# A change to a kernel

A Trainium2 kernel in raw Bass. Each change is traced through the code before it is run; then its result is given, and at the end why.

## The inputs

From the reference program:

~~~python
D_MODEL = 1024
BATCH = 1
SEQ = 256
DEPTH = 1
NSA_WIDTH = D_MODEL // 2
POOL_WIDTH = D_MODEL // 4
SGU_WIDTH = D_MODEL // 4
MIX_WIDTH = NSA_WIDTH + POOL_WIDTH + SGU_WIDTH
NSA_HEADS = 8
NSA_KV_GROUPS = 2
HEADS_PER_GROUP = NSA_HEADS // NSA_KV_GROUPS
HEAD_DIM = NSA_WIDTH // NSA_HEADS
KV_WIDTH = NSA_KV_GROUPS * HEAD_DIM
GATE_WIDTH = NSA_HEADS * 3
CMP_STRIDE = 16
CMP_LEN = 2 * CMP_STRIDE
CMP_HIDDEN = 2 * HEAD_DIM
SEL_BLOCK = 64
SEL_TOPK = 16
N_LOCAL_SEL = 2
SEL_RATIO = SEL_BLOCK // CMP_STRIDE
SEL_AGG = (1.0, 2.0, 2.0, 2.0, 1.0)
FORCE_SCORE = 1e9
WINDOW = 512
Q_BLOCK = 128
REL_BUCKETS = 32
REL_MAX_DIST = 1024
POOL_WINDOWS = (2, 4, 8, 16)
POOL_GROUPS = len(POOL_WINDOWS)
POOL_CH = POOL_WIDTH // POOL_GROUPS
SGU_GROUPS = 4
SGU_CH = SGU_WIDTH // SGU_GROUPS
SGU_CHUNK = 128
IN_WIDTHS = (NSA_WIDTH, KV_WIDTH, KV_WIDTH, KV_WIDTH, KV_WIDTH, KV_WIDTH, KV_WIDTH,
             GATE_WIDTH, POOL_WIDTH, SGU_WIDTH, SGU_WIDTH)
MEM_LEN = 256
def setup_inputs(seed=0):
    out = dict(first_inputs(seed))
    for name, value in second_inputs(seed + 1).items():
        if name != "x":
            out[name + "_2"] = value
    return out
def setup_inputs(seed=0):
    import zlib
    import numpy as np
    out = dict(_drawn_inputs(seed))
    spreads = {}
    factors = {'cmp_b1': 8.0,
     'cmp_b2': 8.0,
     'sgu_norm_b': 8.0,
     'conv_b': 6.864,
     'mlstm_head_norm_w_2': 7.432}
    for name, (base, spread) in spreads.items():
        noise = np.random.default_rng([zlib.crc32(name.encode()), seed]).standard_normal(out[name].shape)
        drawn = base * np.exp(spread * noise) if base else spread * noise
        out[name] = __import__('jax').numpy.asarray(drawn.astype(out[name].dtype))
    for name, factor in factors.items():
        out[name] = (out[name] * factor).astype(out[name].dtype)
    return out
~~~

## The kernel

This version passes the check below. Parts that the changes do not touch are left out, as marked.

~~~python
from contextlib import ExitStack
import concourse.bass as bass
from concourse import mybir
F32 = mybir.dt.float32
F32R = mybir.dt.float32r
ALU = mybir.AluOpType
ACT = mybir.ActivationFunctionType
AX = mybir.AxisListType
P = 128
S = 256
META = 16
T = META + S
D = 1024
KT = D // P
HEADS, GROUPS, HD = 8, 2, 64
NCMP = 15
CSTRIDE = 16
CMP_FIRST = P // CSTRIDE - 1
FFN_TILES = 22
E_TILES = 16
GELU_HEAD = 1
MEM_HEADS = 4
# ... lines 23 to 28 stand in the diff
           ("pool", 2), ("mk", 8), ("sgu_mix", 0), ("pool_mix", 0), ("w_out", 8), ("mv", 4), ("mq", 8), ("mv2", 4),
           ("mo", 8), ("up", 44), ("down", 24), ("conv_in", 64), ("conv_out", 16), ("lgates", 1), ("lk", 8),
           ("lq", 8), ("lv", 16), ("oz", 32), ("lout", 16)]
CHUNK = {}
NCHUNKS = 0
for _name, _n in _LAYOUT:
    CHUNK[_name] = NCHUNKS
    NCHUNKS += _n
_TILES = dict(sgu_v=1, cmp=1, vsw=1, sgu_mix=1, pool_mix=2, mv=2, mv2=2, down=8, conv_out=8, lout=2)
TILE = {}
_t = 0
for _name, _n in _LAYOUT:
    TILE[_name] = _t
# ... lines 42 to 53 left out
NORM_X, NORM_MEM, NORM_MIX, NORM_X1, NORM_MEMOUT, NORM_X2, NORM_FFN, NORM_H0, NORM_H1, NORM_FINAL = range(10)
PRE_X, PRE_H1 = range(2)
RAW_X1, RAW_X2, RAW_H0, RAW_H1 = range(4)
ACT_MEM = 4
ACT_FFN = ACT_MEM + MEM_HEADS
# ... lines 59 to 65 stand in the diff
def span(k, w):
    return slice(k * w, (k + 1) * w) if isinstance(k, int) else bass.ds(k * w, w)
class Chain:
    def __init__(self, eng, sem):
        self.eng, self.sem, self.count = eng, sem, 0
        self.earlier = 0
    def begin_round(self, i, notes):
        self.earlier, self.body_end = notes * i, self.count + notes
    def end_rounds(self, rounds, notes):
        assert self.count == self.body_end
        self.earlier, self.count = 0, self.count + notes * (rounds - 1)
# ... lines 77 to 80 left out
    def wait(self):
        self.eng.wait_ge(self.sem, self.count + self.earlier)
    def link(self, ins):
        self.note(ins)
        self.wait()
def build(nc, weights, x_in, mem_in, meta_in, params, final_gain, rel_bias, onehot, out, bias_rows):
    with ExitStack() as ctx:
        def sb(name, shape, dt=F32):
            return ctx.enter_context(nc.sbuf_tensor(name, shape, dt))
        def sem(name):
            return ctx.enter_context(nc.semaphore(name))
# ... lines 92 to 96 left out
        XR = sb("XR", [P, KT, T])
# ... lines 98 to 101 left out
        AH = sb("AH", [P, E_TILES * T], F32R)
        AL = sb("AL", [P, E_TILES * T], F32R)
        cst = sb("cst", [P, NCOLS])
        ident = sb("ident", [P, P])
        ones_d = sb("ones_d", [P, P])
        ones_h = sb("ones_h", [P, P])
# ... lines 108 to 114 stand in the diff
        rb = sb("rb", [33, HEADS])
        sel = sb("sel", [LHEADS, LHEADS, P])
        small = sb("small", [P, 160])
        AR = sb("AR", [P, 12200])
        def col(name, i=0, w=1):
            return cst[:, COL[name] + i:COL[name] + i + w]
# ... lines 121 to 132 left out
        bias = ar(0, HEADS, S)
# ... lines 134 to 158 left out
        mv = ar(11532, 2, 2)
        rs2 = ar(11536, 2)
        mx4 = ar(11540, 4)
        sm4 = ar(11544, 4)
        rc4 = ar(11548, 4)
# ... lines 164 to 169 stand in the diff
        squares = [ar(at, 512) for at in (3072, 4608, 5120, 5632)]
        sqv = SQ[:, :, :].rearrange("p a b -> p (a b)")
# ... lines 172 to 194 left out
        lk = yv.rearrange("p (a b) -> p a b", a=KT)
# ... lines 196 to 218 left out
        acol = small[:, 0:12].rearrange("p (a b) -> p a b", a=3)
        ACC = [psum("acc0", 512), psum("acc1", 512)]
# ... lines 221 to 226 stand in the diff
            sem("rf_zero"), sem("sum_ready"), sem("cmp_hidden"), sem("cmp_copied"), sem("rest_pool"))
        rel_loaded = sem("rel_loaded")
        bias_stored, bias_loaded, out_stored = sem("bias_stored"), sem("bias_loaded"), sem("out_stored")
        weights_loaded = [sem(f"weights_loaded{s}") for s in range(SLOTS)]
        hi_ready, lo_ready, chunk_done = sem("hi_ready"), sem("lo_ready"), sem("chunk_done")
        evacuated = [sem("evacuated0"), sem("evacuated1")]
# ... lines 233 to 238 stand in the diff
        normed, normed_hi, normed_lo = sem("normed"), sem("normed_hi"), sem("normed_lo")
        mem_normed, mem_hi, mem_lo = sem("mem_normed"), sem("mem_hi"), sem("mem_lo")
        rstd_ready = sem("rstd_ready")
# ... lines 242 to 273 left out
        def wait_evacuated(eng, t, i=0):
            eng.wait_ge(evacuated[t % 2], t // 2 + 1 + 2 * i)
        def wait_chunk(eng, n, i=0):
            eng.wait_ge(chunk_done, n + 1 + 4 * i)
        def freed(ins, t):
            ins.then_inc(evacuated[t % 2], 1)
        def wait_y(eng, update):
            eng.wait_ge(y_ready, 7 * update + 7)
            wait_evacuated(eng, TILE[("w_out", "mo", "down")[update]] + KT - 1)
        def a_hi(k, w=S):
            return AH[:, span(k, w)]
# ... lines 285 to 291 stand in the diff
            return lambda k: part[:, (8 + k) * T + lo:(9 + k) * T]
        def l_out(part, k):
            if k < 8:
                return (XH if part is AH else XL)[:, k, 0:S]
# ... lines 296 to 302 left out
        def _(sp):
            sp.dma_start(rb[0:32, :], rel_bias).then_inc(rel_loaded, 16)
            sp.dma_start(hot[0:33, :], onehot).then_inc(rel_loaded, 16)
            for c in range(2):
                sp.dma_start(XR[:, 4 * c:4 * c + 4, META:T], x_in[:, 4 * c:4 * c + 4, :]).then_inc(x_loaded[c], 16)
# ... lines 308 to 330 left out
        def _(pool):
# ... lines 332 to 340 left out
            def sum_pairs(count, lo):
                for k in range(0, KT, 2):
                    pool.wait_ge(sq_ready, 8 * count + k + 2)
                    nc.gpsimd.tensor_tensor(SQ[:, k, lo:T], SQ[:, k, lo:T], SQ[:, k + 1, lo:T], ALU.add).then_inc(pair_summed, 1)
            def rest(pre, lo, h, l):
                for k in range(1, KT, 2):
                    pool.wait_ge(normed_hi, 8 * pre + k + 1)
                    nc.gpsimd.tensor_tensor(l(k), SQ[:, k, lo:T], h(k).bitcast(F32), ALU.subtract).then_inc(rest_pool, 1)
            nc.gpsimd.memset(ones_d[:, :], 1.0 / D).then_inc(consts_ready, 1)
            nc.gpsimd.memset(ones_h[:, :], 1.0 / 512).then_inc(consts_ready, 1)
# ... lines 351 to 361 stand in the diff
            pool.wait_ge(mem_sq, 1)
            for half in (4, 2, 1):
                ins = nc.gpsimd.tensor_tensor(KTm[:, 0:half, :], KTm[:, 0:half, :], KTm[:, half:2 * half, :], ALU.add)
# ... lines 365 to 373 left out
            nc.gpsimd.affine_select(out=sw, in_=sw, compare_op=ALU.is_ge, fill=0.0, base=0,
                                    pattern=[[0, 4], [1, P]], channel_multiplier=-1).then_inc(sgu_masked, 1)
# ... lines 376 to 412 left out
            with pool.Fori(0, E_TILES) as i:
                pool.wait_ge(c_conv, i + 1)
                nc.gpsimd.tensor_tensor(Yc, Yc, rstd[:, :], ALU.mult).then_inc(c_scaled, 1)
            sum_squares(lambda m: pool.wait_ge(sq_ready, SQ_H1 + m + 1), 0)
            rest(PRE_H1, 0, l_in(AH, 0), l_in(AL, 0))
            def l_mask(h):
                pool.wait_ge(l_decay, 2 * h + 1)
                for s, (keys, first, at) in enumerate(L_KEYS):
                    w = min(keys, S - first) if s else P - META
                    nc.gpsimd.affine_select(out=Dl[0:keys, at:at + w], in_=Dl[0:keys, at:at + w], compare_op=ALU.is_ge, fill=0.0,
                                            base=0 if s else META, pattern=[[1, w]], channel_multiplier=-1).then_inc(l_masked, 1)
            l_mask(0)
            for h in range(LHEADS):
# ... lines 426 to 428 left out
                nc.gpsimd.tensor_tensor(sqh[:, 0:2, :], sqh[:, 0:2, :], sqh[:, 2:4, :], ALU.add).then_inc(l_summed, 1)
# ... lines 430 to 432 left out
        def _(act):
            chain = Chain(act, act_steps)
            def hi(n, i=0):
# ... lines 436 to 438 left out
                nc.scalar.activation(w_hi[:, n % SLOTS, :], raw[:, n % SLOTS, :], ACT.Copy).then_inc(hi_ready, 1)
            def ahead(n, i=0):
                if n + AHEAD < NCHUNKS:
# ... lines 442 to 452 stand in the diff
            def wait_x(update, k):
                act.wait_ge(x_updated, KT // 2 * update + k // 2 + 1)
            def raw_to_hi(lo, u, gain):
                dst = raw_parts(lo)[0]
                for k in range(KT):
                    wait_x(u, k)
                    nc.scalar.activation(dst(k), XR[:, k, lo:T], ACT.Copy, scale=col(gain, k)).then_inc(raw_hi, 1)
            def square_x(lo, update):
                for k in range(0, KT, 2):
                    wait_x(update, k + 1)
                    nc.scalar.activation(SQ[:, k:k + 2, lo:T], XR[:, k:k + 2, lo:T], ACT.Square).then_inc(sq_ready, 2)
            def to_y(t, m, gain, n):
                if m == KT // 2:
                    load_root()
                if m == KT - 1:
                    wait_chunk(act, n)
                    nc.scalar.activation(SQ[:, m, META:T], acc(t)[:, 0:S], ACT.Square).then_inc(last_sq, 1)
                    freed(nc.scalar.activation(Y[:, m, META:T], acc(t)[:, 0:S], ACT.Copy, scale=col(gain, m)), t)
                else:
                    wait_chunk(act, n)
# ... lines 473 to 486 stand in the diff
                to_hi(PRE_X, META, raw_parts(META)[0], k)
            hi(3)
            act.wait_ge(bias_vec, 1)
            nc.scalar.activation(vec[0:HEADS, :], OB[0][0:HEADS, :], ACT.Copy).then_inc(bias_copied, 1)
            n, t = CHUNK["kc"], TILE["kc"]
            wait_chunk(act, n)
            for g in range(GROUPS):
                src = acc(t)[g * HD:(g + 1) * HD, 0:S]
# ... lines 495 to 507 left out
            act.wait_ge(stat_ready, NORM_MEM + 1)
            nc.scalar.activation(root_m[:, 0:S], PTB[:, 0:S], ACT.Sqrt, bias=eps_col).then_inc(root_ready, 1)
# ... lines 510 to 554 left out
            for h in range(HEADS):
# ... lines 556 to 559 left out
                for b in range(4):
                    lo, w = (P * b, P) if b < 2 else (S * (b - 1), S)
# ... lines 562 to 580 left out
                if h == 0:
                    act.wait_ge(mem_normed, 1)
                    nc.scalar.activation(MH[:, :, :], mem_raw, ACT.Copy).then_inc(mem_hi, 1)
                act.wait_ge(turned, h + 1)
                nc.scalar.activation(PTx[:, :, :], PTB[:, :].rearrange("p (b t) -> p b t", b=2)[:, :, 0:384],
                                     ACT.Copy).then_inc(copied, 1)
                fill_act(h)
            for j in range(2):
                wait_evacuated(act, TILE["pool_mix"])
                wait_evacuated(act, TILE["pool_mix"] + 1)
                nc.scalar.activation(a_hi(4 + j), t512[:, j * S:(j + 1) * S], ACT.Copy).then_inc(mix_hi, 1)
            for j in range(2):
                act.wait_ge(sgu_gated, 1)
                nc.scalar.activation(a_hi(6 + j), vg[:, j, :], ACT.Copy).then_inc(mix_hi, 1)
# ... lines 595 to 599 left out
            def v_act(name, q):
                n, t = CHUNK[name] + 2 * q, TILE[name] + q
                wait_chunk(act, n + 1)
                h = q + (2 if name == "mv2" else 0)
# ... lines 604 to 610 stand in the diff
            ahead(CHUNK["mv"] + 2)
# ... lines 612 to 618 stand in the diff
                    act.wait_ge(m_turned, h - 1)
                for b in range(2):
                    last = nc.scalar.activation(Em[:, h % 2, b, :], SC[:, (h % 2) * 512 + b * S:(h % 2) * 512 + (b + 1) * S],
                                                ACT.Exp, bias=small[:, 16 + 2 * h + b:17 + 2 * h + b],
# ... lines 623 to 626 left out
            def m_copy(h):
# ... lines 628 to 630 left out
                nc.scalar.activation(PTm[:, h % 2, :, :], PTB[:, (h % 2) * 512:(h % 2) * 512 + 512].rearrange("p (m t) -> p m t", m=2),
                                     ACT.Copy).then_inc(m_copied, 1)
            def m_hi(h):
                act.wait_ge(m_outs, h + 1)
                nc.scalar.activation(AH[:, 2 * h * S:(2 * h + 2) * S], OB[h % 2][:, :], ACT.Copy).then_inc(act_hi, 1)
# ... lines 636 to 656 left out
            for m in range(KT):
# ... lines 658 to 667 stand in the diff
                    n, t = CHUNK["up"] + 2 * p + v, TILE["up"] + 2 * p + v
                    ahead(n, i)
                    wait_evacuated(act, t, i)
                    nc.scalar.activation((Gt, Vt)[v][:, p % 2, :], Ut[:, v, :], ACT.Identity, bias=taps[:, span(p + 2 * i, 1), 4 * v + 3],
                                         scale=taps[:, span(p + 2 * i, 1), 4 * v + 2]).then_inc(f_init, 1)
# ... lines 673 to 677 left out
            def ffn_hidden(p, i, dst):
                act.wait_ge(act_ready, p + 1 + 2 * i)
                nc.scalar.activation(dst, Ft[:, p % 2, :], ACT.Copy).then_inc(act_hi, 1)
# ... lines 681 to 688 left out
            for m in range(KT):
                n, t = CHUNK["down"] + 3 * m, TILE["down"] + m
# ... lines 691 to 701 stand in the diff
                    ahead(n + c, i)
# ... lines 703 to 706 left out
                nc.scalar.activation(a_hi(i, T), Fc, ACT.Copy).then_inc(act_hi, 1)
            with act.Fori(0, E_TILES) as i:
                conv_act(i)
            for m in range(KT):
                n, t = CHUNK["conv_out"] + 2 * m, TILE["conv_out"] + m
                ahead(n)
                ahead(n + 1)
# ... lines 714 to 720 stand in the diff
                ahead(CHUNK["lk"] + m)
                to_hi(PRE_H1, 0, l_in(AH, 0), m)
            for m in range(KT):
                ahead(CHUNK["lq"] + m)
                if m == 0:
                    wait_evacuated(act, TILE["lgates"])
                    nc.scalar.activation(gx[0:36, :], gx[0:36, :], ACT.Identity, bias=col("gate_b")[0:36]).then_inc(g_raw, 1)
# ... lines 728 to 730 left out
                    nc.scalar.activation(gl[32:36, :], ge[32:36, :], ACT.Ln, bias=ones_1[32:36, 0:1]).then_inc(g_ln, 1)
            def decay(h):
# ... lines 733 to 737 left out
                for s, (keys, first, at) in enumerate(L_KEYS):
                    last = nc.scalar.activation(Dl[0:keys, at:at + S - first], PTB[0:keys, first:S], ACT.Exp,
                                                bias=acol[0:keys, s, h:h + 1])
# ... lines 741 to 784 left out
            def square_half(i):
# ... lines 786 to 789 left out
                src = acc(TILE["lout"] + i)[:, :] if i < 2 else SC[:, span(i - 2, 512)]
# ... lines 791 to 796 left out
            for b in range(2):
                chain.link(square_half(2 + b))
                act.wait_ge(half_based, 1)
                nc.scalar.activation(small[:, 46 + b:47 + b], small[:, 42 + b:43 + b], ACT.Sqrt, bias=small[:, 44 + b:45 + b],
                                     scale=1.0 / D).then_inc(final_root, 1)
            for b in range(2):
                act.wait_ge(final_rstd, b + 1)
# ... lines 804 to 819 stand in the diff
                for _ in range(products):
                    nc.tensor.matmul(SC[:, 0:P], ones_d[:, :], ident[:, :], start=True, stop=True)
            def begin(n, t, first, i=0):
# ... lines 823 to 834 stand in the diff
                    nc.tensor.matmul(acc(t)[:, 0:w], wh, xh(k), start=(k0 == 0 and k == order[0]), stop=False)
                    nc.tensor.matmul(acc(t)[:, 0:w], wh, xl(k), start=False, stop=False)
                    last = nc.tensor.matmul(acc(t)[:, 0:w], wl, xh(k), start=False, stop=(k0 + nk == total and k == order[-1]))
                last.then_inc(chunk_done, 1)
# ... lines 839 to 841 left out
            def pair_tokens(n, t, xh, xl, between=None):
                begin(n + 1, t, True)
# ... lines 844 to 856 stand in the diff
            def xl(k):
                return XL[:, k, META:T]
            def xha(k):
                return XH[:, k, :]
            def xla(k):
# ... lines 862 to 872 stand in the diff
            pair_tokens(CHUNK["vsw"], TILE["vsw"], xh, xl)
            chunk(CHUNK["ks"], TILE["ks"], xh, xl, S)
            chunk(CHUNK["kw"], TILE["kw"], xh, xl, S)
            pe.wait_ge(mem_summed, 1)
            nc.tensor.matmul(PTB[:, 0:S], ones_d[:, :], KTm[:, 0, :], start=True, stop=True).then_inc(stat_ready, 1)
            pe.wait_ge(cmp_in, 2)
            for c in range(2):
# ... lines 880 to 882 left out
                for k in range(KT):
                    j, cols = KT * c + k, slice(k * P, (k + 1) * P)
                    rows = slice(2048 + 64 * j, 2048 + 64 * (j + 1))
# ... lines 886 to 891 left out
            pe.wait_ge(root_ready, 1)
            pe.wait_ge(bias_copied, 1)
            nc.tensor.transpose(OB[1][:, 0:32], ch[0:32, 0:P], ident[0:32, 0:32])
            nc.tensor.transpose(OB[0][:, 0:32], ch[32:64, P:S], ident[32:64, 32:64]).then_inc(cmp_hidden, 1)
# ... lines 896 to 943 left out
            def qk(h):
# ... lines 945 to 951 left out
                for b in range(2):
                    for c in range(2):
                        rows = slice(c * HD, (c + 1) * HD)
# ... lines 955 to 988 left out
            def mem_h(k):
                return MH[:, k, :]
            def mem_l(k):
# ... lines 992 to 1023 left out
            for m in range(KT):
                chunk(CHUNK["w_out"] + m, TILE["w_out"] + m, a_hi, a_lo, S, ready=mix_ready if m == 0 else None,
# ... lines 1026 to 1032 stand in the diff
                for j in (2 * h, 2 * h + 1):
                    wait_evacuated(pe, TILE["mq"] + j)
# ... lines 1035 to 1051 left out
            def m_pv(h):
# ... lines 1053 to 1057 left out
                for v in range(2):
                    for m in range(2):
                        last = nc.tensor.matmul(OB[h % 2][:, v * S:(v + 1) * S], VM[:, 2 * h + v, m, :], PTm[:, h % 2, m, :],
# ... lines 1061 to 1067 stand in the diff
                    m_qk(0)
                if m == 4:
# ... lines 1070 to 1085 left out
            for m in range(KT):
                chunk(CHUNK["mo"] + m, TILE["mo"] + m, a_hi, a_lo, S,
# ... lines 1088 to 1096 stand in the diff
            with pe.Fori(1, FFN_TILES // 2) as i:
                ffn_pe(i)
            for m in range(KT):
                for c in range(3):
                    chunk(CHUNK["down"] + 3 * m + c, TILE["down"] + m, ffn_hi, ffn_lo, S, k0=8 * c,
                          nk=min(8, FFN_TILES - 8 * c), total=FFN_TILES,
# ... lines 1103 to 1111 stand in the diff
            with pe.Fori(1, E_TILES) as i:
                conv_pe(i)
            for m in range(KT):
                for c in range(2):
                    chunk(CHUNK["conv_out"] + 2 * m + c, TILE["conv_out"] + m, lambda k: a_hi(k, T), lambda k: a_lo(k, T), T,
                          k0=8 * c, total=E_TILES, ready=(lambda k: pe.wait_ge(act_lo, ACT_CONV + k + 1)) if m == 0 else None)
# ... lines 1118 to 1124 stand in the diff
                    pe.wait_ge(g_rows, 3)
                    for s, (lo, w) in enumerate(((0, P), (P, P), (2 * P, META))):
                        last = nc.tensor.transpose(OB[0][0:w, 4 * s:4 * s + 4], gA[0:LHEADS, lo:lo + w], ident[0:LHEADS, 0:LHEADS])
                    last.then_inc(g_turned, 1)
            def l_qk(h):
                if h == 0:
                    wait_evacuated(pe, TILE["lk"] + 7)
# ... lines 1132 to 1193 left out
            def rows_product(n, o, x, j, b, last):
                w = n % SLOTS
                hi, lo = (p(j)[:, b * P:(b + 1) * P] for p in x)
# ... lines 1197 to 1222 left out
        def _(dve):
            chain = Chain(dve, vec_steps)
            V = nc.vector
            def lo(n, i=0):
                dve.wait_ge(hi_ready, n + 1 + 4 * i)
                s = n % SLOTS
                V.tensor_tensor(w_lo[:, s, :], raw[:, s, :], w_hi[:, s, :].bitcast(F32), ALU.subtract).then_inc(lo_ready, 1)
# ... lines 1230 to 1242 stand in the diff
                    dve.wait_ge(normed_hi, 8 * pre + k + 1)
                    V.tensor_tensor(l(k), SQ[:, k, a:T], h(k).bitcast(F32), ALU.subtract).then_inc(normed_lo, 1)
            def raw_rest(u, gain, a, k):
                dve.wait_ge(raw_hi, 8 * u + k + 1)
# ... lines 1247 to 1265 stand in the diff
            V.memset(rb[32:33, :], MASKED).then_inc(consts_ready, 1)
# ... lines 1267 to 1275 stand in the diff
            n, t = CHUNK["vc"], TILE["vc"]
            wait_chunk(dve, n)
            for g in range(GROUPS):
                src = acc(t)[g * HD:(g + 1) * HD, 0:S]
# ... lines 1280 to 1291 left out
            for v in range(2):
                for g in range(GROUPS):
                    src = KC2[:, v, g, :].rearrange("p (c l) -> p l c", l=CSTRIDE)
# ... lines 1295 to 1300 left out
            V.tensor_copy(AH[:, 2048:3072], rf).then_inc(cmp_in, 1)
# ... lines 1302 to 1329 left out
            for g in range(GROUPS):
                rows = slice(g * HD, (g + 1) * HD)
# ... lines 1332 to 1410 left out
            def fill_late(h):
# ... lines 1412 to 1419 left out
                if h == HEADS - 1:
# ... lines 1421 to 1429 left out
                    for r in range(2):
                        t, rows = TILE["pool_mix"] + r, slice(r * HD, (r + 1) * HD)
# ... lines 1432 to 1488 left out
            ahead(CHUNK["mv"])
# ... lines 1490 to 1496 stand in the diff
                                AX.X, ALU.max, negate=True).then_inc(m_max, 1)
# ... lines 1498 to 1529 left out
            m_lo(3)
# ... lines 1531 to 1537 stand in the diff
                    n, t = CHUNK["up"] + 2 * p + v, TILE["up"] + 2 * p + v
                    wait_chunk(dve, n, i)
                    if not first:
# ... lines 1541 to 1547 left out
            def ffn_taps(p, v, i):
                dst = (Gt, Vt)[v][:, p % 2, :]
# ... lines 1550 to 1552 left out
                V.scalar_tensor_tensor(out=dst[:, 2:S], in0=Ut[:, v, 0:S - 2], scalar=taps[:, span(p + 2 * i, 1), 4 * v],
                                       in1=dst[:, 2:S], op0=ALU.mult, op1=ALU.add).then_inc(u_tapped, 1)
# ... lines 1555 to 1562 left out
            ffn_taps(FFN_TILES - 1, 1, 0)
# ... lines 1564 to 1570 stand in the diff
            base_hi = ACT_CONV
            def conv_dve(i):
                n, t = CHUNK["conv_in"], TILE["conv_in"]
# ... lines 1574 to 1582 left out
                V.scalar_tensor_tensor(out=Yc, in0=CX[:, 0:T], scalar=ctaps[:, span(i, 1), 0], in1=Yc, op0=ALU.mult, op1=ALU.add).then_inc(c_conv, 1)
# ... lines 1584 to 1601 left out
            for m in range(KT):
                n, t = CHUNK["conv_out"] + 2 * m, TILE["conv_out"] + m
                ahead(n)
                wait_chunk(dve, n + 1)
# ... lines 1606 to 1625 stand in the diff
                freed(V.tensor_scalar(lq[:, m, :], acc(t)[:, 0:S], S ** -0.5, None, ALU.mult), t)
# ... lines 1627 to 1733 left out
def _pack_weights(np, a):
# ... lines 1735 to 1743 left out
    def deep(w):
        rows = [w[r:r + D] for r in range(0, w.shape[0], D)]
# ... lines 1746 to 1759 left out
    mv = lin(a["w_mv"][0])
    parts += lin(a["w_mk"][0]) + lin(a["w_out"][0]) + pairs_of("mv", mv[0:4]) + lin(a["w_mq"][0]) + pairs_of("mv2", mv[4:8])
    parts += lin(a["w_mo"][0])
    up = a["w_up"][0]
# ... lines 1764 to 1771 left out
    lq, lk, lv, lo, lz, lg = np.split(a["mlstm_in_w_2"][0], [1024, 2048, 4096, 6144, 8192], axis=1)
# ... lines 1773 to 1797 left out
    sb = a["sgu_b"][0]
# ... lines 1799 to 1847 left out
~~~

## The check

Each version is built for the chip and then run in the instruction-level simulator with its race detector on. The run must end, and the outputs must be finite and agree with the reference within bounds. A version can fail by a data race, a semaphore race, a deadlock, NaN or inf, wrong values, a read of memory that it has not written, or a refusal by the build. The simulator fills memory that was never written with NaN and refuses most reads of bytes that still belong to an earlier tile. The race detector takes semaphore waits and drains, with what follows from them, as order. Queue order serves between TensorE's matmuls and transposes, except in the row-tile case below; on another engine it does not order a compute instruction's write after an earlier compute instruction's read, whatever the distance. It also counts as data races, when nothing orders them, two engines on one PSUM bank and 32-partition quadrant, reads included; two matmuls from different row tiles of one tiling mode into one bank and quadrant; and two Pool instructions in which different Q7 cores both read or both write the same 16 partitions, the cores being counted from each operand's start partition. A wait on an engine's compute instruction covers its earlier compute instructions. Most reads of SBUF or PSUM bytes last written under another tensor's name are refused, padding included.

## Change 1, to the kernel above

~~~diff
--- before.py
+++ after.py
@@ -23,6 +23,8 @@
 LHEADS = 4
 EPS = 1e-6
 MASKED = -1.0e30
+STRIPS = 4
+STRIP = P // STRIPS
 SLOTS = 4
 AHEAD = SLOTS - 1
 _LAYOUT = [("kc", 1), ("vc", 1), ("vsw", 2), ("ks", 1), ("kw", 1), ("cmp", 4), ("q", 4), ("gates", 1), ("sgu_v", 2), ("sgu_u", 2),
@@ -59,7 +61,7 @@
 ACT_CONV = ACT_FFN + FFN_TILES
 ACT_LSTM = ACT_CONV + E_TILES
 SQ_H1, SQ_FINAL = 32, 40
-WARM = 28
+WARM, WARM_SPREAD = 7, 20
 WARM_START, WARM_X = 10, 12
 L_KEYS = ((P, 0, 0), (P, P - META, S), (META, S - META, 2 * S - P + META))
 L_PROBS = 2 * S - P + 2 * META
@@ -108,7 +110,7 @@
         ones_1 = sb("ones_1", [P, P])
         Y = sb("Y", [P, KT, T])
         SQ = sb("SQ", [P, KT, T])
-        root = sb("root", [P, T])
+        root = sb("root", [P, T // STRIPS])
         rstd = sb("rstd", [P, T])
         root_m = sb("root_m", [P, T])
         rstd_m = sb("rstd_m", [P, T])
@@ -164,6 +166,7 @@
         t512 = ar(11552, 512)
         ch = ar(4096, S)
         SS = sb("SS", [P, T])
+        pick = sb("pick", [P, STRIPS])
         final_row = ar(3584, D)
         scaled = ar(0, 2, 512)
         final = ar(1024, 2, D)
@@ -221,6 +224,9 @@
         SC = psum("scores", 1024)
         PTB = psum("turned", 1024)
         OB = [psum("outs0", 512), psum("outs1", 512)]
+        spread_at = P
+        def spread(w):
+            return OB[1][:, spread_at:spread_at + w]
         x_loaded = [sem("x_loaded0"), sem("x_loaded1")]
         meta_loaded, mem_loaded, params_loaded, gains_loaded = sem("meta_loaded"), sem("mem_loaded"), sem("params_loaded"), sem("gains_loaded")
         rf_zero, sum_ready, cmp_hidden, cmp_copied, rest_pool = (
@@ -233,6 +239,7 @@
         consts_ready = sem("consts_ready")
         sgu_masked = sem("sgu_masked")
         sq_ready, stat_ready, root_ready = sem("sq_ready"), sem("stat_ready"), sem("root_ready")
+        inverted, rstd_spread = sem("inverted"), sem("rstd_spread")
         mem_sq, last_sq, mem_summed, pair_summed, l_summed = sem("mem_sq"), sem("last_sq"), sem("mem_summed"), sem("pair_summed"), sem("l_summed")
         raw_hi, raw_lo, squared_rstd, u_tapped = sem("raw_hi"), sem("raw_lo"), sem("squared_rstd"), sem("u_tapped")
         c_conv, c_scaled = sem("c_conv"), sem("c_scaled")
@@ -285,7 +292,7 @@
         def a_lo(k, w=S):
             return AL[:, span(k, w)]
         def wait_rstd(eng, e):
-            eng.wait_ge(rstd_ready, max(e, 1))
+            eng.wait_ge(rstd_ready, (NORM_X1, NORM_X2, NORM_H0, NORM_H1).index(e) + 1)
         def raw_parts(lo):
             return (lambda k: XH[:, k, lo:T]), (lambda k: XL[:, k, lo:T])
         def l_in(part, lo):
@@ -351,11 +358,14 @@
             nc.gpsimd.memset(ones_1[:, :], 1.0).then_inc(consts_ready, 1)
             chain.link(nc.gpsimd.memset(ident[:, :], 0.0))
             chain.link(nc.gpsimd.memset(sel[:, :, :], 0.0))
+            chain.link(nc.gpsimd.memset(pick[:, :], 0.0))
+            nc.gpsimd.affine_select(out=pick[:, :], in_=pick[:, :], compare_op=ALU.not_equal, fill=1.0, base=0,
+                                    pattern=[[-STRIP, STRIPS]], channel_multiplier=1).then_inc(consts_ready, 1)
             nc.gpsimd.affine_select(out=ident[:, :], in_=ident[:, :], compare_op=ALU.not_equal, fill=1.0, base=0,
                                     pattern=[[-1, P]], channel_multiplier=1).then_inc(consts_ready, 1)
             nc.gpsimd.affine_select(out=sel[:, :, :], in_=sel[:, :, :], compare_op=ALU.not_equal, fill=1.0, base=0,
                                     pattern=[[-1, LHEADS], [0, P]], channel_multiplier=1).then_inc(consts_ready, 1)
-            pool.wait_ge(consts_ready, 7)
+            pool.wait_ge(consts_ready, 8)
             nc.gpsimd.memset(AR[:, 2048:3072], 0.0).then_inc(rf_zero, 1)
             sum_pairs(0, META)
             rest(PRE_X, META, *raw_parts(META))
@@ -442,11 +452,14 @@
                     hi(n + AHEAD, i)
             def load_root():
                 nc.scalar.activation(small[:, 157:158], eps_col, ACT.Sqrt)
-            def take_root(e, w, lo, dst=root, loaded=False):
+            def take_root(e, w, loaded=False):
                 if not loaded:
                     load_root()
                 act.wait_ge(stat_ready, e + 1)
-                nc.scalar.activation(dst[:, lo:T], OB[1][:, 0:w], ACT.Sqrt, bias=eps_col).then_inc(root_ready, 1)
+                nc.scalar.activation(root[:, 0:w // STRIPS], OB[1][:, 0:w // STRIPS], ACT.Sqrt, bias=eps_col).then_inc(root_ready, 1)
+            def keep_rstd(e, w):
+                act.wait_ge(rstd_spread, max(e, 1))
+                nc.scalar.activation(rstd[:, T - w:T], spread(w), ACT.Copy).then_inc(rstd_ready, 1)
             def to_hi(pre, lo, dst, k):
                 act.wait_ge(normed, 8 * pre + k + 1)
                 nc.scalar.activation(dst(k), SQ[:, k, lo:T], ACT.Copy).then_inc(normed_hi, 1)
@@ -473,14 +486,14 @@
                     nc.scalar.activation(Y[:, m, META:T], acc(t)[:, 0:S], ACT.Copy, scale=col(gain, m)).then_inc(y_ready, 1)
                     freed(nc.scalar.activation(SQ[:, m, META:T], acc(t)[:, 0:S], ACT.Square), t)
             eps_col = small[:, 158:159]
-            act.wait_ge(consts_ready, 7)
+            act.wait_ge(consts_ready, 8)
             nc.scalar.activation(small[:, 156:157], eps_col, ACT.Square)
             for k in range(0, KT, 2):
                 if k % 4 == 0:
                     act.wait_ge(x_loaded[k // 4], 16)
                 nc.scalar.activation(SQ[:, k:k + 2, META:T], XR[:, k:k + 2, META:T], ACT.Square).then_inc(sq_ready, 2)
             hi(0)
-            take_root(NORM_X, S, META)
+            take_root(NORM_X, S)
             hi(1)
             hi(2)
             for k in range(KT):
@@ -604,7 +617,7 @@
                 freed(nc.scalar.activation(VM[:, 2 * h:2 * h + 2, :, :].rearrange("p r b c -> p b r c"),
                                            acc(t)[:, :].rearrange("p (b r c) -> p b r c", b=2, r=2), ACT.Copy), t)
             ahead(CHUNK["mv"])
-            take_root(NORM_MIX, S, META, loaded=True)
+            take_root(NORM_MIX, S, loaded=True)
             ahead(CHUNK["mv"] + 1)
             raw_to_hi(META, RAW_X1, "g_mem_pre")
             v_act("mv", 0)
@@ -612,7 +625,8 @@
             square_x(META, 0)
             v_act("mv", 1)
             ahead(CHUNK["mv"] + 3)
-            take_root(NORM_X1, S, META)
+            take_root(NORM_X1, S)
+            keep_rstd(NORM_X1, S)
             def m_exp(h):
                 act.wait_ge(m_max, h + 1)
                 if h >= 2:
@@ -658,10 +672,11 @@
                 n, t = CHUNK["mo"] + m, TILE["mo"] + m
                 ahead(n)
                 to_y(t, m, "g_mem_post", n)
-            take_root(NORM_MEMOUT, S, META, loaded=True)
+            take_root(NORM_MEMOUT, S, loaded=True)
             raw_to_hi(META, RAW_X2, "g_ffn_pre")
             square_x(META, 1)
-            take_root(NORM_X2, S, META)
+            take_root(NORM_X2, S)
+            keep_rstd(NORM_X2, S)
             taps = col("ffn_conv", 0, 176).rearrange("p (a b) -> p a b", b=8)
             def ffn_act(p, i, hidden):
                 for v in range(2):
@@ -691,11 +706,12 @@
                 for c in range(3):
                     ahead(n + c)
                 to_y(t, m, "g_ffn_post", n + 2)
-            take_root(NORM_FFN, S, META, loaded=True)
+            take_root(NORM_FFN, S, loaded=True)
             act.wait_ge(meta_loaded, 16)
             raw_to_hi(0, RAW_H0, "g_conv")
             square_x(0, 2)
-            take_root(NORM_H0, T, 0)
+            take_root(NORM_H0, T)
+            keep_rstd(NORM_H0, T)
             def conv_act(i):
                 n, t = CHUNK["conv_in"], TILE["conv_in"]
                 for c in range(3):
@@ -714,7 +730,8 @@
                 wait_evacuated(act, t)
                 nc.scalar.activation(XH[:, m, :], XR[:, m, :], ACT.Copy, scale=col("g_mlstm", m)).then_inc(raw_hi, 1)
                 nc.scalar.activation(SQ[:, m, :], XR[:, m, :], ACT.Square).then_inc(sq_ready, 1)
-            take_root(NORM_H1, T, 0)
+            take_root(NORM_H1, T)
+            keep_rstd(NORM_H1, T)
             n, t = CHUNK["lgates"], TILE["lgates"]
             ahead(n)
             for m in range(KT):
@@ -804,16 +821,29 @@
                 nc.scalar.activation(final[:, b, 0:512], scaled[:, b, :], ACT.Copy, scale=small[:, 48 + b:49 + b]).then_inc(final_ready[b], 1)
         @block.tensor
         def _(pe):
+            def sum_strips(src, w, start, stop):
+                w //= STRIPS
+                for r in range(STRIPS):
+                    last = nc.tensor.matmul(OB[1][r * STRIP:(r + 1) * STRIP, 0:w], ones_d[:, 0:STRIP], src[:, r * w:(r + 1) * w],
+                                            start=start, stop=stop)
+                return last
+            def spread_rstd(e, w):
+                pe.wait_ge(inverted, max(e, 1))
+                w //= STRIPS
+                for r in range(STRIPS):
+                    last = nc.tensor.matmul(OB[1][:, spread_at + r * w:spread_at + (r + 1) * w], pick[:, r:r + 1].to_broadcast([P, P]),
+                                            root[:, 0:w], start=True, stop=True)
+                last.then_inc(rstd_spread, 1)
             def stat_x(e, count, w):
                 for k in range(0, KT, 2):
                     pe.wait_ge(pair_summed, 4 * count + k // 2 + 1)
-                    last = nc.tensor.matmul(OB[1][:, 0:w], ones_d[:, :], SQ[:, k, T - w:T], start=(k == 0), stop=(k == KT - 2))
+                    last = sum_strips(SQ[:, k, T - w:T], w, k == 0, k == KT - 2)
                 last.then_inc(stat_ready, 1)
             def stat_sum(e, count, last_ready, w):
                 pe.wait_ge(sum_ready, count)
-                nc.tensor.matmul(OB[1][:, 0:w], ones_d[:, :], SS[:, T - w:T], start=True, stop=False)
+                sum_strips(SS[:, T - w:T], w, True, False)
                 last_ready()
-                nc.tensor.matmul(OB[1][:, 0:w], ones_d[:, :], SQ[:, KT - 1, T - w:T], start=False, stop=True).then_inc(stat_ready, 1)
+                sum_strips(SQ[:, KT - 1, T - w:T], w, False, True).then_inc(stat_ready, 1)
             def stat_y(e, count):
                 stat_sum(e, count, lambda: pe.wait_ge(last_sq, count), S)
             def keep_warm(products):
@@ -823,12 +853,14 @@
                 pe.wait_ge(lo_ready, n + 1 + 4 * i)
                 if first and t >= 2:
                     pe.wait_ge(evacuated[t % 2], t // 2 + 2 * i)
-            def chunk(n, t, xh, xl, w, i=0, k0=0, nk=KT, total=KT, ready=None, order=None):
+            def chunk(n, t, xh, xl, w, i=0, k0=0, nk=KT, total=KT, ready=None, order=None, between=None):
                 begin(n, t, k0 == 0, i)
                 s = n % SLOTS
                 order = order or range(k0, k0 + nk)
                 for k in order:
                     j = k - k0
+                    if between and j == KT // 2:
+                        between()
                     if ready:
                         ready(k)
                     wh, wl = w_hi[:, s, j * P:(j + 1) * P], w_lo[:, s, j * P:(j + 1) * P]
@@ -844,13 +876,13 @@
                 for b in range(2):
                     o = acc(t)[:, b * S:(b + 1) * S].rearrange("p (r c) -> p r c", r=2)
                     for k in range(KT):
+                        if between and b == 0 and k == KT // 2:
+                            between()
                         cols = slice(k * P, (k + 1) * P)
                         wh, wl = slots(w_hi, n, cols), slots(w_lo, n, cols)
                         nc.tensor.matmul(o, xh(k)[:, b * P:(b + 1) * P], wh, start=(k == 0), stop=False)
                         nc.tensor.matmul(o, xl(k)[:, b * P:(b + 1) * P], wh, start=False, stop=False)
                         last = nc.tensor.matmul(o, xh(k)[:, b * P:(b + 1) * P], wl, start=False, stop=(k == KT - 1))
-                    if b == 0 and between:
-                        between()
                 last.then_inc(chunk_done, 2)
             def xh(k):
                 return XH[:, k, META:T]
@@ -862,11 +894,13 @@
                 return XL[:, k, :]
             def pre_ready(pre):
                 return lambda k: pe.wait_ge((normed_lo, rest_pool)[k % 2], 4 * pre + k // 2 + 1)
-            pe.wait_ge(consts_ready, 7)
+            pe.wait_ge(consts_ready, 8)
             keep_warm(WARM_START)
             stat_x(NORM_X, 0, S)
             pe.wait_ge(rel_loaded, 32)
             nc.tensor.matmul(OB[0][0:HEADS, :], rb[:, :], hot[0:33, :], start=True, stop=True).then_inc(bias_vec, 1)
+            keep_warm(WARM_X)
+            spread_rstd(NORM_X, S)
             keep_warm(WARM_X)
             chunk(CHUNK["kc"], TILE["kc"], xh, xl, S, ready=pre_ready(PRE_X))
             chunk(CHUNK["vc"], TILE["vc"], xh, xl, S)
@@ -1026,7 +1060,7 @@
                       order=(0, 1, 2, 4, 5, 6, 7, 3) if m == 0 else None)
             stat_y(NORM_MIX, 1)
             for q in range(2):
-                pair_tokens(CHUNK["mv"] + 2 * q, TILE["mv"] + q, mem_h, mem_l)
+                pair_tokens(CHUNK["mv"] + 2 * q, TILE["mv"] + q, mem_h, mem_l, (lambda: spread_rstd(NORM_MIX, S)) if q == 0 else None)
             def raw_ready(u):
                 return lambda k: pe.wait_ge(raw_lo, 8 * u + k + 1)
             def m_qk(h):
@@ -1061,7 +1095,8 @@
                                                 start=(m == 0), stop=(m == 1))
                 last.then_inc(m_outs, 1)
             for m in range(KT):
-                chunk(CHUNK["mq"] + m, TILE["mq"] + m, xh, xl, S, ready=raw_ready(RAW_X1) if m == 0 else None)
+                chunk(CHUNK["mq"] + m, TILE["mq"] + m, xh, xl, S, ready=raw_ready(RAW_X1) if m == 0 else None,
+                      between=(lambda: spread_rstd(NORM_X1, S)) if m == 1 else None)
                 if m == 0:
                     stat_x(NORM_X1, 1, S)
                 if m == 2:
@@ -1088,9 +1123,12 @@
                       ready=(lambda k: pe.wait_ge(act_lo, ACT_MEM + k // 2 + 1)) if m == 0 else None)
             stat_y(NORM_MEMOUT, 2)
             keep_warm(WARM)
+            spread_rstd(NORM_MEMOUT, S)
+            keep_warm(WARM_SPREAD)
             def ffn_pe(i, first=False):
                 for r in range(4):
-                    chunk(CHUNK["up"] + r, TILE["up"] + r, xh, xl, S, i=i, ready=raw_ready(RAW_X2) if first and r == 0 else None)
+                    chunk(CHUNK["up"] + r, TILE["up"] + r, xh, xl, S, i=i, ready=raw_ready(RAW_X2) if first and r == 0 else None,
+                          between=(lambda: spread_rstd(NORM_X2, S)) if first and r == 1 else None)
                     if first and r == 0:
                         stat_x(NORM_X2, 2, S)
             ffn_pe(0, True)
@@ -1103,9 +1141,12 @@
                           ready=(lambda k: pe.wait_ge(act_lo, ACT_FFN + k + 1)) if m == 0 else None)
             stat_y(NORM_FFN, 3)
             keep_warm(WARM)
+            spread_rstd(NORM_FFN, S)
+            keep_warm(WARM_SPREAD)
             def conv_pe(i, first=False):
                 for r in range(4):
-                    chunk(CHUNK["conv_in"] + r, TILE["conv_in"] + r, xha, xla, T, i=i, ready=raw_ready(RAW_H0) if first and r == 0 else None)
+                    chunk(CHUNK["conv_in"] + r, TILE["conv_in"] + r, xha, xla, T, i=i, ready=raw_ready(RAW_H0) if first and r == 0 else None,
+                          between=(lambda: spread_rstd(NORM_H0, T)) if first and r == 1 else None)
                     if first and r == 0:
                         stat_x(NORM_H0, 3, T)
             conv_pe(0, True)
@@ -1118,7 +1159,7 @@
             chunk(CHUNK["lgates"], TILE["lgates"], xha, xla, T, ready=raw_ready(RAW_H1))
             stat_sum(NORM_H1, 4, lambda: pe.wait_ge(sq_ready, SQ_H1 + KT), T)
             for m in range(KT):
-                chunk(CHUNK["lk"] + m, TILE["lk"] + m, xha, xla, T)
+                chunk(CHUNK["lk"] + m, TILE["lk"] + m, xha, xla, T, between=(lambda: spread_rstd(NORM_H1, T)) if m == 0 else None)
             for m in range(KT):
                 chunk(CHUNK["lq"] + m, TILE["lq"] + m, l_in(AH, META), l_in(AL, META), S, ready=pre_ready(PRE_H1) if m == 0 else None)
                 if m == 5:
@@ -1230,13 +1271,14 @@
             def ahead(n, i=0):
                 if n + AHEAD < NCHUNKS:
                     lo(n + AHEAD, i)
-            def reciprocal_root(e, a):
+            def invert_root(e, w):
                 dve.wait_ge(root_ready, e + 1)
-                V.reciprocal(rstd[:, a:T], root[:, a:T]).then_inc(rstd_ready, 1)
-                wait_rstd(dve, e)
-            def apply_norm(pre, gain, a, h, l, k):
+                V.reciprocal(root[:, 0:w // STRIPS], root[:, 0:w // STRIPS]).then_inc(inverted, 1)
+            def wait_spread(e):
+                dve.wait_ge(rstd_spread, max(e, 1))
+            def apply_norm(pre, gain, a, r, h, l, k):
                 if k < KT:
-                    V.scalar_tensor_tensor(out=SQ[:, k, a:T], in0=XR[:, k, a:T], scalar=col(gain, k), in1=rstd[:, a:T],
+                    V.scalar_tensor_tensor(out=SQ[:, k, a:T], in0=XR[:, k, a:T], scalar=col(gain, k), in1=r,
                                            op0=ALU.mult, op1=ALU.mult).then_inc(normed, 1)
                 k -= 2
                 if k >= 0 and k % 2 == 0:
@@ -1247,19 +1289,30 @@
                 V.scalar_tensor_tensor(out=XL[:, k, a:T], in0=XR[:, k, a:T], scalar=col(gain, k),
                                        in1=XH[:, k, a:T].bitcast(F32), op0=ALU.mult, op1=ALU.subtract).then_inc(raw_lo, 1)
             def post_norm(e, update, gain, a, between=None):
-                reciprocal_root(e, META)
+                invert_root(e, S)
                 wait_y(dve, update)
+                wait_spread(e)
                 scaled = chain.count
-                for k in range(0, KT, 2):
+                def scale(k):
                     chain.note(V.tensor_tensor(Y[:, k:k + 2, META:T], Y[:, k:k + 2, META:T],
-                                               rstd[:, META:T].unsqueeze(1).to_broadcast([P, 2, S]), ALU.mult))
-                    if k:
-                        add(k - 2, update, scaled)
-                add(KT - 2, update, scaled)
+                                               spread(S).unsqueeze(1).to_broadcast([P, 2, S]), ALU.mult))
+                def rest(k):
+                    raw_rest(update, gain, a, k)
+                    raw_rest(update, gain, a, k + 1)
+                scale(0)
+                scale(2)
+                add(0, update, scaled)
+                scale(4)
+                add(2, update, scaled)
+                rest(0)
+                scale(6)
+                add(4, update, scaled)
+                rest(2)
+                add(6, update, scaled)
                 if between:
                     between()
-                for k in range(KT):
-                    raw_rest(update, gain, a, k)
+                rest(4)
+                rest(6)
             def add(k, update, scaled):
                 dve.wait_ge(vec_steps, scaled + k // 2 + 1)
                 V.tensor_tensor(XR[:, k:k + 2, META:T], XR[:, k:k + 2, META:T], Y[:, k:k + 2, META:T], ALU.add).then_inc(x_updated, 1)
@@ -1267,9 +1320,10 @@
             V.memset(small[:, 158:159], EPS).then_inc(consts_ready, 1)
             lo(0)
             dve.wait_ge(gains_loaded, 16)
-            reciprocal_root(NORM_X, META)
+            invert_root(NORM_X, S)
+            wait_spread(NORM_X)
             for k in range(KT + 1):
-                apply_norm(PRE_X, "g_mix_pre", META, *raw_parts(META), k)
+                apply_norm(PRE_X, "g_mix_pre", META, spread(S), *raw_parts(META), k)
             lo(1)
             lo(2)
             ahead(CHUNK["kc"])
@@ -1490,7 +1544,8 @@
             post_norm(NORM_MIX, 0, "g_mem_pre", META, lambda: ahead(CHUNK["mv"] + 1))
             for c in range(2, 4):
                 ahead(CHUNK["mv"] + c)
-            reciprocal_root(NORM_X1, META)
+            invert_root(NORM_X1, S)
+            wait_rstd(dve, NORM_X1)
             def m_maximum(h):
                 dve.wait_ge(m_scores, h + 1)
                 V.tensor_reduce(small[:, 16 + 2 * h:18 + 2 * h], SC[:, (h % 2) * 512:(h % 2) * 512 + 512].rearrange("p (b m) -> p b m", b=2),
@@ -1531,7 +1586,8 @@
             for m in range(KT):
                 ahead(CHUNK["mo"] + m)
             post_norm(NORM_MEMOUT, 1, "g_ffn_pre", META)
-            reciprocal_root(NORM_X2, META)
+            invert_root(NORM_X2, S)
+            wait_rstd(dve, NORM_X2)
             taps = col("ffn_conv", 0, 176).rearrange("p (a b) -> p a b", b=8)
             def ffn_dve(p, i, first=False):
                 for v in range(2):
@@ -1564,7 +1620,8 @@
             for c in range(24):
                 ahead(CHUNK["down"] + c)
             post_norm(NORM_FFN, 2, "g_conv", 0)
-            reciprocal_root(NORM_H0, 0)
+            invert_root(NORM_H0, T)
+            wait_rstd(dve, NORM_H0)
             V.tensor_tensor(rstd2, rstd[:, :], rstd[:, :], ALU.mult).then_inc(squared_rstd, 1)
             ctaps = col("conv_taps", 0, 48).rearrange("p (a b) -> p a b", b=3)
             chain.link(V.memset(CX[:, 0:2], 0.0))
@@ -1606,20 +1663,21 @@
                 freed(V.tensor_tensor(XR[:, m, :], acc(t)[:, 0:T], XR[:, m, :], ALU.add), t)
                 ahead(n + 1)
                 raw_rest(RAW_H1, "g_mlstm", 0, m)
-            reciprocal_root(NORM_H1, 0)
+            invert_root(NORM_H1, T)
+            wait_rstd(dve, NORM_H1)
             def lk_tiles(first, end):
                 for m in range(first, end):
                     n, t = CHUNK["lk"] + m, TILE["lk"] + m
                     wait_chunk(dve, n)
                     freed(V.tensor_tensor(lk[:, m, :], acc(t)[:, 0:T], rstd[:, :], ALU.mult), t)
-                    apply_norm(PRE_H1, "g_mlstm", 0, l_in(AH, 0), l_in(AL, 0), m)
+                    apply_norm(PRE_H1, "g_mlstm", 0, rstd[:, :], l_in(AH, 0), l_in(AL, 0), m)
                     ahead(n)
             n, t = CHUNK["lgates"], TILE["lgates"]
             wait_chunk(dve, n)
             freed(V.tensor_tensor(gx[0:36, :], acc(t)[0:36, 0:T], rstd[0:36, :], ALU.mult), t)
             ahead(n)
             lk_tiles(0, KT)
-            apply_norm(PRE_H1, "g_mlstm", 0, l_in(AH, 0), l_in(AL, 0), KT)
+            apply_norm(PRE_H1, "g_mlstm", 0, rstd[:, :], l_in(AH, 0), l_in(AL, 0), KT)
             for m in range(KT):
                 n, t = CHUNK["lq"] + m, TILE["lq"] + m
                 wait_chunk(dve, n)
~~~

### Trace

1. Hunks in order.
- `STRIPS = 4`, `STRIP = 32`; warm-up counts, writing only `SC`.
- `root` shrinks to [128, 68]; new `pick` [128, 4]; `spread(w)` is `OB[1][:, 128:128+w]`.
- New semaphores `inverted`, `rstd_spread`; `wait_rstd` renumbered.
- Pool builds `pick`; three `consts_ready` waits go from 7 to 8.
- ScalarE: `take_root` reads `OB[1][:, 0:w//4]`; `keep_rstd` copies `spread` to `rstd` at X1, X2, H0, H1.
- TensorE: `sum_strips`, `spread_rstd`, a `between` hook in `chunk`, a moved hook in `pair_tokens`, eight spread calls.
- VectorE: `invert_root` in place, `wait_spread`, `apply_norm` takes `r`, `post_norm` reordered.

2. `consts_ready`. Pool gives three memsets plus `pick`, `ident`, `sel` = 6; VectorE gives `rb` and `EPS` = 2. The total is 8, so a wait for 8 needs every increment. `chain.link` orders the memset of `pick` before its select. The index is p − 32j, zero at p = 32j, so `pick[32j, j] = 1` and the rest stays 0. TensorE reads `pick` after `pe.wait_ge(consts_ready, 8)`.

3. Values. For w = 256, strip r writes partitions 32r..32r+31, columns 0:64, with the mean square of tokens 64r..64r+63. `take_root` and `invert_root` cover all 128 partitions, columns 0:64. Spread r has a stationary operand whose row 32r is all ones, so the output on every partition is `root[32r, 0:64]`, placed at columns 128+64r: 128, 192, 256, 320, ending at 384. Token order is restored. For w = 272 the strip is 68 wide, equal to `root`'s width, and the spread ends at 400, inside the 512-column bank. All of `root[:, 0:w]` is written and finite before TensorE reads it, so zero rows of `pick` never multiply NaN.

4. Written-bits. Do four open groups in one bank clear each other? The Trainium skill, "PSUM — Partial Sum Buffer", says a first matmul clears its bank only on the quadrants it writes, and that groups in different quadrants are independent. In `stat_x` each strip has `start` at k = 0 on its own quadrant and accumulates at k = 2, 4, 6. The four spread matmuls each start and stop, overwrite their columns, and clear bits, not data. A spread inside a `chunk` group targets `OB[1]`, not `acc(t)`, so that partial sum is untouched.

5. Operand legality. Strip outputs start at partitions 0, 32, 64, 96; the Trainium skill, "TensorE: Matmul & The Clock Gate", lists these four as column tile positions taken from the output's start partition. All strips use rows 0..127, one row tile. The same page carries a remark on quadrant 3 in its XBUS table, against a measured 4×4 packing. Whether the build takes an fp32 stationary operand with step 0 (`to_broadcast([P, P])`), the Trainium skill does not say. These two operands stay open. VectorE's `scalar_tensor_tensor` and `tensor_tensor` each have one PSUM input, and write SBUF.

6. Counts. `inverted` and `rstd_spread` rise once per norm except NORM_MEM and NORM_FINAL: X→1, MIX→2, X1→3, MEMOUT→4, X2→5, FFN→6, H0→7, H1→8, equal to `max(e, 1)`. `root_ready` includes the NORM_MEM root, so `e + 1` holds. `rstd_ready` rises in `keep_rstd` only among the printed lines: X1→1, X2→2, H0→3, H1→4, matching the index. Each has one incrementing engine. Other callers of `wait_rstd` may be in left-out lines.

7. `root` hazards. ScalarE write → `root_ready` → VectorE reciprocal → `inverted` → TensorE read. The next ScalarE write waits `stat_ready`, incremented by a matmul later than the previous spread; a wait covers the engine's earlier instructions, so the read is finished.

8. `OB[1]`, one bank, every neighbour.
- Spread write against ScalarE's root read: ordered by `root_ready` then `inverted`.
- NORM_X: VectorE reads `spread` for k = 0..7. The next printed write is the transpose into `OB[1][:, 0:32]`, after chunk `kc`, whose k = 7 waits `rest_pool` ≥ 4 ← `normed_hi` ≥ 8 ← `normed` ≥ 8, the last read.
- MIX: can `stat_x(NORM_X1)` start while `scale(4)` or `scale(6)` still reads? Its own wait, `pair_summed` ≥ 5, follows only `add(0)`. But chunk `mq` 0 stands before it with `raw_ready`, waiting `raw_lo` ≥ 8 at k = 7, from `rest(6)`, issued after `scale(6)`. That closes it. Chunks `up` 0 (`raw_lo` ≥ 16) and `conv_in` 0 (≥ 24) do the same for MEMOUT and FFN.
- `keep_rstd(X1)`: the next write is `m_pv(1)`, which reads `PTm` written by ScalarE's later `m_copy`; its wait lines are left out. After X2, `stat_y` waits `last_sq` from ScalarE. After H0, `stat_sum` follows `lgates`, which waits `raw_lo` from VectorE, past `wait_rstd`. After H1, `lq` 0 waits `normed_lo`, also past `wait_rstd`.

9. `rstd`. The first write is now `keep_rstd(X1)`, columns 16:272; H0 and H1 write 0:272 before the `rstd[:, :]` reads. Earlier readers: the ScalarE write follows `rstd_spread` ← `inverted`, incremented at the point of VectorE's stream where the old write stood, and that wait covers VectorE's earlier reads of `rstd`. Pool's read in the conv loop precedes `c_scaled`, whose consumer lines are left out.

10. Deadlock, MIX. TensorE `begin(mv+1)` needs `lo(mv+1)`, issued before `ahead(mv)`. At k = 4 it waits `inverted` ≥ 2 ← `root_ready` ≥ 3 ← ScalarE after `hi(mv+3)`, whose slot was chunk mv−1's, already done. VectorE's new early `rest(0)` waits `raw_hi` ≥ 1, 2; ScalarE reaches `raw_to_hi` after `hi(mv+4)`, whose slot is chunk mv's, and that pair needs only the spread. `raw_hi` 1, 2 need `add(0)`; 3, 4 need `add(2)`; both are issued before `rest(0)`. `add(k)` waits `scaled + k//2 + 1`, each after its `scale(k)`. No cycle.

11. Deadlock, kept norms. X1: `mq` 1 needs `lo(mv+5)` from `ahead(mv+2)` and tile mv+1 freed by `v_act("mv", 1)`, both before the root. X2: `up` 1 needs `lo(up+1)` from `ahead(mo+6)` and tile mo+7. H0: `lo(conv_in+1)` from `ahead(down+22)` and tile down+7. H1: `lk` 0 needs `lo(lk)` from `ahead(conv_out+14)` and tile conv_out+7. All precede the blocking `keep_rstd` and `wait_rstd`. The X2 and H0 hooks sit in the `first` trip, and all four sit outside `Fori`. Some other `pair_tokens` calls are left out.

12. Weighing. No printed line shows a race, a miscount, a cycle or an unwritten read. The riskiest new access is `scale(6)` reading `OB[1]` against the next `stat_x`, closed by `pe.wait_ge(raw_lo, 8 * u + k + 1)` at k = 7. The remaining risk is a build refusal of the step-0 stationary operand or the partition-96 output. The forecast is a pass.

Verdict before the run: it passes the check (chance of passing: 64 in 100).

### Result

The version passed the check. It also gave the right result on a Trainium2 chip.

## Why change 1 passed

A near version failed with a data race:

~~~text
PsumBankConflict: PSUM bank conflict (core 0): PE WRITE(outs1) and the earlier PE WRITE(outs1) both use PSUM bank 7, partitions 0-31, and nothing orders them: the earlier instruction is PE instruction #40 and engine PE is only synchronized with PE instructions through #26. PSUM collision: two Tensor Engine matmuls from different row tiles (stationary operands at SBUF partitions 0 and 32, tiling mode 32x128) write the same PSUM bank quadrant (partitions 0-127 and 0-127) without ordering. The PE array runs different row tiles of one tiling mode concurrently; on trn2 this is NRT error 1004 (PSUM_COLLISION) at 4 or more fp32 columns per matmul and silently wrong sums at 1-2 columns.
[cut]
~~~

From that version to this one (the hunks that bear on the fault; 2 others are left out):

~~~diff
--- before.py
+++ after.py
@@ -167,4 +167,5 @@
         ch = ar(4096, S)
         SS = sb("SS", [P, T])
+        pick = sb("pick", [P, STRIPS])
         final_row = ar(3584, D)
         scaled = ar(0, 2, 512)
@@ -358,4 +359,7 @@
             chain.link(nc.gpsimd.memset(ident[:, :], 0.0))
             chain.link(nc.gpsimd.memset(sel[:, :, :], 0.0))
+            chain.link(nc.gpsimd.memset(pick[:, :], 0.0))
+            nc.gpsimd.affine_select(out=pick[:, :], in_=pick[:, :], compare_op=ALU.not_equal, fill=1.0, base=0,
+                                    pattern=[[-STRIP, STRIPS]], channel_multiplier=1).then_inc(consts_ready, 1)
             nc.gpsimd.affine_select(out=ident[:, :], in_=ident[:, :], compare_op=ALU.not_equal, fill=1.0, base=0,
                                     pattern=[[-1, P]], channel_multiplier=1).then_inc(consts_ready, 1)
@@ -829,7 +832,6 @@
                 w //= STRIPS
                 for r in range(STRIPS):
-                    rows = slice(r * STRIP, (r + 1) * STRIP)
-                    last = nc.tensor.matmul(OB[1][:, spread_at + r * w:spread_at + (r + 1) * w], ones_d[rows, :], root[rows, 0:w],
-                                            start=True, stop=True)
+                    last = nc.tensor.matmul(OB[1][:, spread_at + r * w:spread_at + (r + 1) * w], pick[:, r:r + 1].to_broadcast([P, P]),
+                                            root[:, 0:w], start=True, stop=True)
                 last.then_inc(rstd_spread, 1)
             def stat_x(e, count, w):
~~~

The weak place is `spread_rstd`: four back-to-back matmuls write `OB[1]`, one bank, on partitions 0 to 127, with no wait between them. The rule is in the check and in the Trainium skill, "PSUM — Partial Sum Buffer": TensorE writes from different row tiles of one tiling mode may not share a bank and quadrant at once, even at disjoint columns. The message agrees with that page.

The near version used `ones_d[rows, :], root[rows, 0:w]`, with `rows` starting at 0, 32, 64, 96. The message names stationary operands at partitions 0 and 32, mode 32x128, both outputs on partitions 0-127 of `outs1`. That is likely strips r = 0 and r = 1. Each writes at least 64 columns, above the message's 4 for error 1004 (not run on a chip).

This version uses `pick[:, r:r + 1].to_broadcast([P, P])` against `root[:, 0:w]`. Both operands span all 128 partitions, so the four matmuls share one row tile and queue order serves. `pick[32r, r] = 1` does the selecting instead of the slice.

`sum_strips` also puts four matmuls in this bank. Its stationary `ones_d[:, 0:STRIP]` always starts at partition 0, and each output has its own quadrant.

The trace in hindsight. Two statements in step 8 are wrong, though neither changes the verdict. `pair_summed` ≥ 5 does not follow only `add(0)`: on ScalarE `square_x(META, 0)` stands after `raw_to_hi(META, RAW_X1, "g_mem_pre")`, whose k = 7 waits `x_updated` ≥ 4 from `add(6)`, so that wait already covers `scale(6)`. After X2 the `last_sq` wait does not guard `stat_y`'s first write, because `stat_sum` issues `sum_strips(SS[:, T - w:T], w, True, False)` before `last_ready()`; the earlier `down` chunks order it, since `begin` waits `lo_ready`, which follows `hi_ready` from ScalarE instructions after `keep_rstd(NORM_X2, S)`. Step 3 came closest to deciding it by reading `pick` as a selector over all 128 partitions. The row-tile question was put only to `sum_strips` (step 5, "All strips use rows 0..127"). It was never put to the four spread matmuls, which share bank and quadrants, and step 12 ranked `scale(6)` as riskiest instead. The build and the chip run settle step 5's doubts: the step-0 fp32 stationary operand and the partition-96 output are accepted. Left-out lines carried step 6 (other `wait_rstd` callers), step 8 (`m_pv`, `m_copy` waits), step 9 (`c_scaled`), step 10 (waits in `hi`) and step 11 (other `pair_tokens` calls).

To carry over. When a change adds consecutive matmuls into one PSUM bank and quadrant, compare the start partitions of their SBUF operands. Slices at 0, 32, 64, 96 are different row tiles and, in one tiling mode, need separate banks or quadrants, a wait or an explicit drain, while full 128-partition operands with a selector stay in one row tile.
